# A change to a kernel

A Trainium2 kernel in raw Bass. Each change is traced through the code before it is run; then its result is given, and at the end why.

## The inputs

From the reference program:

~~~python
D_MODEL = 2048
BATCH = 1
SEQ = 256
DEPTH = 2
DEC_BATCH = 8
DEC_SEQ = 4
PAST_LEN = 2048
PAGE_SIZE = 128
N_META = 16
POOL_WINDOWS = (2, 4, 8, 16)
N_POOL_GROUPS = len(POOL_WINDOWS)
POOL_GROUP = D_MODEL // N_POOL_GROUPS
POOL_STATE = max(POOL_WINDOWS) - 1
HEAD_SIZE = 64
N_HEADS = D_MODEL // HEAD_SIZE
DECAY_LORA = max(32, int(round(1.8 * D_MODEL ** 0.5 / 32)) * 32)
AAA_LORA = max(32, int(round(1.8 * D_MODEL ** 0.5 / 32)) * 32)
MV_LORA = max(32, int(round(1.3 * D_MODEL ** 0.5 / 32)) * 32)
GATE_LORA = max(32, int(round(0.6 * D_MODEL ** 0.8 / 32)) * 32)
D_FF = ((8 * D_MODEL // 3 + 127) // 128) * 128
CONV_WIDTH = 3
N_POOL_LAYERS = (DEPTH + 1) // 2
N_RWKV_LAYERS = DEPTH // 2
NORM_EPS = 1e-6
GN_EPS = 64e-5
kernel_name = "poolformer_rwkv7_convffn_hybrid_step"
~~~

The reference program's inputs, by name, type and shape:

~~~text
x_prompt: float32 [1, 256, 2048]
x_sample: float32 [8, 4, 2048]
state_pool: float32 [1, 8, 15, 2048]
state_rwkv_shift: float32 [1, 8, 2048]
state_rwkv_wkv: float32 [1, 8, 32, 64, 64]
state_ffn_conv: float32 [2, 8, 2, 11008]
meta_tokens: float32 [16, 2048]
norm_mix: float32 [2, 2048]
norm_ffn: float32 [2, 2048]
norm_out: float32 [2048]
pool_w: float32 [1, 4, 512, 512]
pool_scale: float32 [1, 2048]
rwkv_mu: float32 [1, 6, 2048]
rwkv_wr: float32 [1, 2048, 2048]
rwkv_wk: float32 [1, 2048, 2048]
rwkv_wv: float32 [1, 2048, 2048]
rwkv_wo: float32 [1, 2048, 2048]
rwkv_w0: float32 [1, 2048]
rwkv_w1: float32 [1, 2048, 96]
rwkv_w2: float32 [1, 96, 2048]
rwkv_a0: float32 [1, 2048]
rwkv_a1: float32 [1, 2048, 96]
rwkv_a2: float32 [1, 96, 2048]
rwkv_v0: float32 [0, 2048]
rwkv_v1: float32 [0, 2048, 64]
rwkv_v2: float32 [0, 64, 2048]
rwkv_g1: float32 [1, 2048, 256]
rwkv_g2: float32 [1, 256, 2048]
rwkv_kk: float32 [1, 2048]
rwkv_ka: float32 [1, 2048]
rwkv_rk: float32 [1, 32, 64]
rwkv_lnw: float32 [1, 2048]
rwkv_lnb: float32 [1, 2048]
ffn_w_in: float32 [2, 2048, 11008]
ffn_conv_w: float32 [2, 3, 11008]
ffn_conv_b: float32 [2, 11008]
ffn_w_out: float32 [2, 5504, 2048]
~~~

## The kernel

This version passes the check below. Parts that the changes do not touch are left out, as marked.

~~~python
import math
import numpy as np
import concourse.bass as bass
from concourse import mybir
D = 2048
N_META, SEQ = 16, 256
PROMPT = N_META + SEQ
NSEQ, TSAMPLE = 8, 4
TOK = PROMPT + NSEQ * TSAMPLE
KT = D // 128
D_FF = 5504
FT = D_FF // 128
# ... lines 13 to 16 left out
PAIRS = HEADS // 2
C = 64
CHUNKS = 5
PADTOK = C * CHUNKS
PITCH = 320
TAIL = 4 * C
# ... lines 23 to 27 left out
KEPT = TOK - N_META
# ... lines 29 to 31 left out
NORM_EPS = 1e-6
# ... lines 33 to 51 left out
FIRST, COUNT = {}, {}
# ... lines 53 to 60 left out
NPAR = 16 * len(PCOL)
# ... lines 62 to 66 left out
def constants():
# ... lines 68 to 71 left out
    row = np.arange(128) % 64
# ... lines 73 to 92 left out
def ds(i, n=1):
    return slice(i, i + n) if isinstance(i, int) else bass.ds(i, n)
class Steps:
    def __init__(self, eng, sem):
        self.eng, self.sem, self.base, self.off = eng, sem, 0, 0
    def done(self, ins):
# ... lines 99 to 106 left out
    def leave(self, count):
        assert self.off == self.per, (self.off, self.per)
        self.base, self.off = self.start + self.per * count, 0
def build(nc, W_all, L2_all, xT, params, ffnpar, consts, pool_st, shift_st, wkv_st, conv_st,
# ... lines 111 to 121 left out
    WHI = [sb(f"whi{q}", [128, 8 * 128], f32r) for q in range(4)]
    WLO = [sb(f"wlo{q}", [128, 8 * 128], f32r) for q in range(4)]
# ... lines 124 to 131 left out
    PAR = sb("par", [128, NPAR])
# ... lines 133 to 136 left out
    squares, sumsq, meansq, rnorm = [sb(n, [128, TOK]) for n in ("squares", "sumsq", "meansq", "rnorm")]
    ones = sb("ones", [128, 128])
    at_mix = list(top)
    mix = [sb(f"mix{i}", [128, TOK]) for i in range(4)]
# ... lines 141 to 151 left out
    AHI = sb("act_hi", [128, 16, PITCH], f32r, at=at)[:, :, 0:TOK]
    ALO = sb("act_lo", [128, 16, PITCH], f32r, at=at)[:, :, 0:TOK]
# ... lines 154 to 158 left out
    ulast = sb("ulast", [128, 2 * FT, 18], at=at)
# ... lines 160 to 164 left out
    OHI = sb("o_hi", [128, KT, TOK], f32r, at=[at_k])[:, :, ROW0:]
# ... lines 166 to 169 left out
    xx = sb("xx", [128, KT, TOK], at=at)
    shprev = sb("shift_prev", [128, KT, NSEQ], at=at)
    shlast = sb("shift_last", [128, KT, 9], at=at)
    OLO = sb("o_lo", [128, KT, TOK], f32r, at=list(at_h))[:, :, ROW0:]
    v_all = sb("v_all", [128, KT, TOK], at=at_h)
    AR = [sb(f"ar{i}", [128, 2, PADTOK], at=at_hh) for i in range(2)]
    TK = [[sb(f"tok_{n}{i}", [128, CHUNKS, C], at=at_hh) for n in "bkv"] for i in range(2)]
    GR = [sb(f"gram{i}", [128, CHUNKS, 2, 2, C], at=at_hh) for i in range(2)]
    X = [sb(f"inv{i}", [128, 2, CHUNKS, C], at=at_hh) for i in range(2)]
# ... lines 179 to 187 left out
    BR, KR, VR = [sb(n, [128, PADTOK], at=at_x) for n in ("b_rows", "k_rows", "v_rows")]
# ... lines 189 to 191 left out
    SAX, VX = sb("sax", [128, 9, C], at=at_mix), sb("vx", [128, 9, C], at=at_mix)
# ... lines 193 to 196 left out
    bank = [nc.alloc_psum_tensor(f"bank{i}", [128, 512], f32).ap() for i in range(8)]
# ... lines 198 to 200 left out
    def par(name, m):
        return PAR[:, ds(PCOL[name] + m)]
    eye = con("eye")
    mm_ = nc.tensor.matmul
    def sem(name):
# ... lines 206 to 221 stand in the diff
    prefix_set = [sem(f"prefix_set{i}") for i in range(2)]
    conv_ready = [sem(f"conv_ready{i}") for i in range(2)]
    l2_loaded = [sem(f"l2_loaded{i}") for i in range(2)]
    vec_step, act_step, pool_step = sem("vec_step"), sem("act_step"), sem("pool_step")
    RSEMS = """lora_mm gate_mm kksum_mm bonus_mm trans_mm gram_mm gates_ready kp_ready kksq_ready kkroot
# ... lines 227 to 229 left out
        sout_ready stk_ready trans_bk_mm var_mm var_ready gnroot scaled affine out_ready wkv_stored kkmax_ready z_left ta_ready kr_ready pool_gate act_gate summed""".split()
    (lora_mm, gate_mm, kksum_mm, bonus_mm, trans_mm, gram_mm, gates_ready, kp_ready, kksq_ready, kkroot,
# ... lines 232 to 235 left out
     kkmax_ready, z_left, ta_ready, kr_ready, pool_gate, act_gate, summed) = [sem(n) for n in RSEMS]
    xset_ready = [sem(f"xset_ready{z}") for z in range(2)]
    s0_loaded = [sem(f"s0_loaded{i}") for i in range(2)]
    FIRST_STAGE = -2
    LV = 5
    TAIL_LV = 3
    X_BEFORE = [0, 16, 64, 80, 128]
    OUT_X = {"out00": 16, "out01": 32, "out02": 48, "o": 64, "out10": 80, "out11": 96, "out12": 112}
    H_BEFORE = {"ffn0": 0, "mu2": 16, "mu1": 32, "mu4": 48, "mu5": 64, "mu3": 80, "mu0": 96, "o": 112, "ffn1": 128}
# ... lines 245 to 250 stand in the diff
            return [("r", n)] if phase == "v" and n < 8 else []
        if n < 8:
            return [("w", n)]
        if 10 <= n < 18:
            return [("a", n - 10)]
        if 18 <= n < 24:
            return [("g", p) for p in ((0, 1), (2,), (3,), (4, 5), (6,), (7,))[n - 18]]
        return [("v", n - 28)] if 28 <= n < 36 else []
    def b_read(m, tile):
        half = 3 + tile // 8
        return {"a": 4 * (G["kl"] + W_GROUP) + half, "g": 4 * (G["kl"] + A_GROUP) + half,
# ... lines 262 to 271 stand in the diff
        for s in range(grp + 1):
            d = 1 << s
            dst = win[s % 2]
            n += d
            link(tt(dst[:, :, n:PS0], src[:, :, n:PS0], src[:, :, n - d:PS0 - d], ALU.add))
# ... lines 277 to 280 left out
    def state_windows(tt, grp, link):
# ... lines 282 to 301 left out
    def pipeline(iteration, loop, steps=None, per=0):
# ... lines 303 to 321 left out
    G = FIRST
# ... lines 323 to 340 left out
    with nc.Block() as block:
        @block.sync
        def _(sp):
            def load_group(G_, name, behind=wlo_ready):
                sizes = SIZES[name]
                for q in range(4):
                    if behind is not None:
                        sp.wait_ge(behind, 4 * G_ + (q - 3))
                    sp.dma_start(RAW[q][:, 0:sizes[q] * 128], W_all[4 * G_ + q, :, 0:sizes[q] * 128])\
                        .then_inc(raw_loaded[q], 16)
            def load_rest(name, first=1):
                with sp.Fori(0, COUNT[name] - first) as g:
                    load_group(G[name] + first + g, name)
# ... lines 354 to 363 left out
            def mlp_loads(layer):
                first = f"in{layer}0"
                load_group(G[first], first, wlo_ready if layer else None)
                if layer == 0:
                    sp.wait_ge(pdiff_ready, 4)
                    sp.wait_ge(news_kept, 1)
                    sp.dma_start(pool_out, pext[:, :, PROMPT:]).then_inc(pool_stored, 16)
                    sp.wait_ge(pool_stored, 16)
                    sp.wait_ge(unit_used, end("pool"))
                else:
                    sp.wait_ge(x_done, X_BEFORE[3])
                    sp.wait_ge(wkv_stored, 16 * PAIRS)
                load_mlp(layer)
                load_rest(first)
                for s in range(3):
                    if s:
                        load_rest(f"in{layer}{s}", 0)
                    load_rest(f"out{layer}{s}", 0)
            mlp_loads(0)
            load_group(G["kl"], "kl")
            sp.wait_ge(ulast_saved, 2 * FT + 1)
            sp.dma_start(conv_out[0], ulast).then_inc(conv0_stored, 16)
            sp.wait_ge(conv0_stored, 16)
            sp.dma_start(shprev, shift_st).then_inc(shift_loaded, 16)
            sp.wait_ge(x_done, OUT_X["o"])
            sp.dma_start(x_spill, x).then_inc(spilled, 16)
            sp.wait_ge(shlast_ready, 1)
            sp.dma_start(shift_out, shlast).then_inc(shift_stored, 16)
            load_rest("kl")
            load_rest("v", 0)
            load_rest("r", 0)
            load_group(G["o"], "o")
# ... lines 396 to 410 left out
            with sp.Fori(0, PAIRS // 2 - 2) as g:
# ... lines 412 to 416 left out
            load_group(G["o"] + 1, "o")
            sp.wait_ge(gg_ready, PAIRS)
            sp.wait_ge(pend_ready, PAIRS)
            sp.dma_start(x[:, 0:KT // 2, :], x_spill[:, 0:KT // 2, :]).then_inc(refilled, 16)
            pair_io(PAIRS, 0, weights=False, states=False)
            sp.wait_ge(out_ready, PAIRS)
            sp.wait_ge(wkv_stored, 16 * PAIRS)
            sp.dma_start(x[:, KT // 2:, :], x_spill[:, KT // 2:, :]).then_inc(refilled, 16)
            load_rest("o", 2)
            mlp_loads(1)
            sp.wait_ge(ulast_saved, 4 * FT + 1)
# ... lines 428 to 434 stand in the diff
        def _(pe):
            def three(acc, wh, wl, xh, xl, first, last):
                mm_(acc, wh, xh, start=first, stop=False)
                mm_(acc, wh, xl, start=False, stop=False)
                return mm_(acc, wl, xh, start=False, stop=last)
            def accumulate(G_, ab, name, hi, lo, free=True, rows=None):
                sizes = SIZES[name][2 * ab:2 * ab + 2]
                for i in range(2):
# ... lines 443 to 446 left out
                    for j in range(sizes[i]):
# ... lines 448 to 451 left out
                        mm = three(bank[ab][:, 0:hi.shape[2]], WHI[q][:, w], WLO[q][:, w], hi[:, k, :], lo[:, k, :],
                                   k == 0, k == sum(sizes) - 1)
                    mm.then_inc(unit_used, 1)
            def both(G_, hi, lo, rows):
# ... lines 456 to 459 left out
                for k in range(KT):
# ... lines 461 to 463 left out
                    for ab in range(2):
                        q, w = 2 * ab + k // 8, slice(128 * (k % 8), 128 * (k % 8) + 128)
                        mm = three(bank[ab][:, 0:hi.shape[2]], WHI[q][:, w], WLO[q][:, w], hi[:, k, :], lo[:, k, :],
                                   k == 0, k == KT - 1)
                        if k == 7 and ab == 0:
                            mm.then_inc(unit_used, 1)
                        if k == KT - 1:
                            mm.then_inc(unit_used, 1 + ab)
            def run(name, hi, lo, rows=None, start=0):
                if rows is not None and rows[0] is h_ready and not name.startswith("in"):
                    both(G[name], hi, lo, rows)
                    start = 1
                elif rows is not None:
                    accumulate(G[name], 0, name, hi, lo, rows=rows)
                    if name in ("in00", "in10"):
                        norm_sum(1 + 2 * int(name[2]))
                    accumulate(G[name], 1, name, hi, lo)
                    start = 1
                with pe.Fori(0, COUNT[name] - start) as g:
                    for ab in range(2):
                        accumulate(G[name] + start + g, ab, name, hi, lo)
# ... lines 485 to 491 stand in the diff
                mm_(bank[7][:, 0:TOK], ones, mix[k % 4], start=k == 0, stop=k == KT - 1).then_inc(sq_used, 1)
            for g in range(2):
                pe.wait_ge(pw_loaded[g], 16)
                for q in range(4):
                    grp = 2 * g + q // 2
                    pe.wait_ge(pdiff_ready, grp + 1)
                    if g:
                        pe.wait_ge(pool_evac, 2 * q + 2)
                    for i in range(2):
                        for c in range(4):
# ... lines 502 to 508 stand in the diff
            def mlp(layer):
                for s in range(3):
                    run(f"in{layer}{s}", *((HHI1, HLO1) if layer else (HHI, HLO)),
                        (h_ready, H_BEFORE[f"ffn{layer}"]) if s == 0 else None)
                    run(f"out{layer}{s}", *((AHI1, ALO1) if layer else (AHI, ALO)), (act_ready, FT * layer + SEG0[s]))
            mlp(0)
            norm_sum(2)
            for g in range(COUNT["kl"]):
                if g in (0, G_GROUP):
                    m = KL[2 * g][0]
                    both(G["kl"] + g, *operand(m), (h_ready, H_BEFORE[MIXES[m]]))
# ... lines 520 to 527 left out
            def heads(out, weights, moving, start=True, stop=True):
                for a in range(2):
                    r = slice(HS * a, HS * a + HS)
                    mm = mm_(out(r), weights(r), moving(r), start=start, stop=stop, skip_group_check=True)
# ... lines 532 to 534 left out
            def turned(dst, src):
                for c in range(CHUNKS):
                    mm = heads(lambda r: dst[r, C * c:C * c + C], lambda r: src[r, C * c:C * c + C], lambda r: eye[r, :])
                return mm
            early_done = [0]
            def early_o(upto):
                for u in range(early_done[0], upto):
                    k, ab = divmod(u, 2)
                    if u == 0:
                        pe.wait_ge(wlo_ready, 4 * G["o"] + 4)
# ... lines 545 to 549 left out
                    mm = three(bank[4 + ab][:, 0:ROWS1], WHI[q][:, w], WLO[q][:, w], OHI[:, k, :], OLO[:, k, :], k == 0, k == KT - 1)
                    if k == 7 and ab == 0:
                        mm.then_inc(unit_used, 1)
                    if k == KT - 1:
                        mm.then_inc(unit_used, 1 + ab)
                early_done[0] = upto
            def iteration(t, par, operands=True, inverse=True, chain=True):
                n, m, j = t + 1, 1 - par, t - 1
                last = not inverse and not operands and chain
                def t1_products(l, z):
# ... lines 560 to 567 left out
                    for i, c in enumerate(level_chunks(l, z)):
                        mm = heads(lambda r: bank[2 + z][r, C * i:C * i + C], lambda r: GR[par][r, c, 0, 1, :],
                                   lambda r: X[par][r, 0, c, :])
                    mm.then_inc(t1_mm, 1)
                def update_products(l, z):
# ... lines 573 to 578 left out
                    for i, c in enumerate(cs):
# ... lines 580 to 582 left out
                        mm = heads(lambda r: bank[4 + z][r, at:at + C], lambda r: T1[r, c, :], lambda r: X[par][r, 1, c, :])
                    mm.then_inc(xup_mm, 1)
                def stored_states():
                    pe.wait_ge(s0_loaded[m], by_parity(j, m))
                    pe.wait_ge(tok_vec, made(t + 1))
                    for b in range(NSEQ):
                        a, z = TAILP + TSAMPLE * b, TAILP + TSAMPLE * (b + 1)
                        mm = heads(lambda r: bank[0][r, TAIL:TAIL + 2 * C].rearrange("p (w t) -> p w t", w=2)[:, :, a:z],
# ... lines 591 to 594 left out
                def rows_of_state(c):
# ... lines 596 to 605 left out
                    if c < CHUNKS - 1:
                        mm = heads(lambda r: bank[1][r, 0:C], lambda r: AR[m][r, 1, C * c:C * c + C], lambda r: SS[r, :], start=False)
                    else:
                        heads(lambda r: bank[1][r, 0:C], lambda r: AT[m][r, :], lambda r: SS[r, :], start=False, stop=False)
                        mm = heads(lambda r: bank[1][r, 0:C], lambda r: S0A[r, :], lambda r: eye[r, :], start=False)
                    mm.then_inc(rhs_mm, 1)
                def early_products(c):
# ... lines 613 to 619 left out
                    if c:
                        w = C if c < CHUNKS - 1 else TAILP
                        mm = heads(lambda r: y(r, w), lambda r: SS[r, :], lambda r: AR[m][r, 0, C * c:C * c + w], start=False)
# ... lines 623 to 627 left out
                def late_products(c):
# ... lines 629 to 631 left out
                    mm = heads(lambda r: bank[0][r, C * c:C * c + C], lambda r: SA[r, :], lambda r: GR[m][r, c, 0, 0, :], start=False)
# ... lines 633 to 665 left out
                if operands:
# ... lines 667 to 676 left out
                    for c in range(4):
                        mm = gram(bank[4], 2 * C * c, KR, c)
                    mm.then_inc(gram_mm, 1)
# ... lines 680 to 703 left out
                if chain:
                    pe.wait_ge(sax_ready, j + 1)
                    pe.wait_ge(vx_ready, j + 1)
                    for lo, hi, dst in ((1, 9, bank[1][:, 0:NSEQ * C]), (0, 1, bank[3][:, 4 * C:5 * C])):
# ... lines 708 to 710 left out
                        mm = heads(lambda r: dst[r], lambda r: TK[m][1][r, CHUNKS - 1, :], lambda r: VX[r, lo:hi, :], start=False)
                    mm.then_inc(fin_mm, 1)
# ... lines 713 to 717 left out
                if operands:
# ... lines 719 to 723 left out
                    mm_(bank[7][:, 0:TOK], L2[m][:, 384:512], hidden[:, 3, :], start=False, stop=True).then_inc(gate_mm, 1)
            pe.wait_ge(in_loaded, 16)
            pe.wait_ge(hid_ready, 4)
            pe.wait_ge(a_free, G["o"] - 2)
            pe.wait_ge(b_free, G["o"] - 2)
# ... lines 729 to 732 left out
            for ab in range(2):
                accumulate(G["o"] + 1, ab, "o", OHI, OLO, free=False)
# ... lines 735 to 738 left out
        def _(act):
            steps = Steps(act, act_step)
            activation = nc.scalar.activation
            def split(G_, name, q):
                n = SIZES[name][q] * 128
                act.wait_ge(raw_loaded[q], 16 * G_ - 16)
# ... lines 745 to 754 stand in the diff
                act.wait_ge(unit_used, free)
                def four_tiles(k):
                    for i in range(4):
                        act.wait_ge(mix_ready, n0 + 4 * k + (i + 1))
                        activation(hi[:, 4 * k + i, :], src(4 * k + i, i)[:, row:], ACT.Copy).then_inc(hhi_ready, 1)
# ... lines 760 to 762 left out
                with act.Fori(0, KT // 4 - 1) as k:
                    four_tiles(k + 1)
            mixed = lambda k, i: mix[i]
            def residual_rows(layer, lo, hi):
                for k in range(lo, hi):
                    act.wait_ge(x_done, X_BEFORE[1 + 2 * layer] - KT + k + 1)
                    if layer == 0:
                        act.wait_ge(unit_used, 2 * (k // 4) + 2)
                    activation((HHI, HHI1)[layer][:, k, :], x[:, k, ROW0 if layer else 0:], ACT.Copy,
                               scale=par(f"ffn{layer}", k)).then_inc(hhi_ready, 1)
            def two_rows(m, p):
                hi, n0, row = operand(m)[0], H_BEFORE[MIXES[m]], first_row(m)
# ... lines 775 to 778 left out
                for k in (2 * p, 2 * p + 1):
                    act.wait_ge(mix_ready, n0 + k + 1)
                    activation(hi[:, k, :], mix[k % 4][:, row:], ACT.Copy).then_inc(hhi_ready, 1)
            def up(G_, i, n, j, layer):
# ... lines 783 to 789 left out
                if i == 1:
# ... lines 791 to 793 left out
                    activation((AHI, AHI1)[layer][:, j_local[0], :], act_f[:, 0:kept], ACT.Copy).then_inc(acthi_ready, 1)
            j_local = [0]
            def evac(name, G_, i, g):
# ... lines 797 to 800 left out
                elif name in "rv":
# ... lines 802 to 805 left out
                    row = first_row(name)
                    activation(dst[:, 2 * g + i, row:], bank[i][:, 0:TOK - row], ACT.Copy).then_inc((a_free, b_free)[i], 1)
                elif name == "kl":
# ... lines 809 to 811 left out
                    if m == "k":
                        activation(k_all[:, col, :], src, ACT.Copy).then_inc(free, 1)
                    elif m == "w":
                        activation(hidden[:, 0, :], src, ACT.Tanh).then_inc(free, 1)
                    elif m == "a":
                        activation(hidden[:, 1, :], src, ACT.Copy).then_inc(free, 1)
                    else:
                        activation(hidden[:, 2 + col, :], src, ACT.Tanh, scale=0.5).then_inc(free, 1)
            def iteration(t, par_, operands=True, inverse=True, chain=True, finish=True, outputs=True):
# ... lines 821 to 828 left out
                def output_row():
                    act.wait_ge(out_ready, t - 2)
                    activation(OHI[:, t - 3, :], r_all[:, t - 3, ROW0:], ACT.Copy).then_inc(hhi_ready, 1)
# ... lines 832 to 885 left out
                if chain:
# ... lines 887 to 889 left out
                    activation(SQ, YY[m], ACT.Square).then_inc(ycsq_ready, 1)
# ... lines 891 to 893 left out
                if chain:
                    act.wait_ge(var_mm, j + 1)
                    activation(SD, bank[7][:, 0:TOK], ACT.Ln, scale=1.0 / HS, bias=GN_EPS).then_inc(var_ready, 1)
                    if not ahead(t) and inverse:
                        activation(scrap[:, t - PAIRS + 2:t - PAIRS + 3], ones[:, 0:1], ACT.Exp)
                if ahead(t):
                    steps.wait()
                    activation(TC[:, 0:TOK], TC[:, 0:TOK], ACT.Exp, scale=-0.5, bias=0.5 * math.log(LN_SCALE))\
                        .then_inc(kkroot, 1)
                if operands:
# ... lines 904 to 908 left out
                    act.sem_inc(act_gate, 1)
                    activation(k_all[:, n, :], bank[7][:, 0:TOK], ACT.Copy).then_inc(gg_ready, 1)
            decay_bias = 0.5 * DECAY_SCALE
            def square(k):
                activation(mix[k % 4], x[:, k, :], ACT.Square).then_inc(squared, 1)
            def square_pooled(k):
                act.wait_ge(x_done, k + 1)
                if k >= 4:
                    act.wait_ge(sq_done, k - 3)
                square(k)
            def scaled_x(k):
                activation(xg[:, k, :], x[:, k, :], ACT.Copy, scale=par("mix0", k)).then_inc(xg_ready, 1)
            act.wait_ge(ones_set, 1)
            activation(meansq[:, 0:1], ones[:, 0:1], ACT.Sqrt)
            act.wait_ge(par_loaded, 16)
            for k in range(KT):
                act.wait_ge(x_loaded[k // 4], 16)
                if k >= 4:
                    act.wait_ge(sq_used, k - 3)
# ... lines 928 to 934 left out
            act.sem_inc(whi_ready, end("pool"))
# ... lines 936 to 938 left out
            act.wait_ge(sq_used, KT)
# ... lines 940 to 943 left out
            prev = None
            def transition(name):
# ... lines 946 to 950 left out
                elif name == "o":
                    act.wait_ge(chunk_clear, 1)
                    pipeline(iteration, act.Fori, steps, 1)
                    split(g0 + 1, "o", 0)
                    act.wait_ge(out_ready, PAIRS)
                    activation(OHI[:, PAIRS - 1, :], r_all[:, PAIRS - 1, ROW0:], ACT.Copy).then_inc(hhi_ready, 1)
            for name in NAMES[1:]:
                g0, n = G[name], COUNT[name]
                if prev:
# ... lines 960 to 971 stand in the diff
                    activation(shlast[:, :, 1:9], h[:, :, PROMPT + TSAMPLE - 1:TOK:TSAMPLE], ACT.Copy).then_inc(shlast_ready, 1)
                    split_rows("mu2", mixed, end("out02"))
                else:
                    transition(name)
                done = {"kl": n - 1, "v": 2, "o": 1}.get(name, 0)
                for g in range(done):
                    for q in range(1 if name == "o" else 0, 4):
                        split(g0 + 1 + g, name, q)
                        if q % 2:
# ... lines 981 to 993 stand in the diff
            steps = Steps(vec, vec_step)
            tt, ts, stt = nc.vector.tensor_tensor, nc.vector.tensor_scalar, nc.vector.scalar_tensor_tensor
            def link(ins):
                steps.done(ins)
                steps.wait()
            def split(G_, name, q):
                n = SIZES[name][q] * 128
# ... lines 1001 to 1011 stand in the diff
                def two_tiles(k, i):
                    for d in (2, 3):
                        if later(k) or i:
                            vec.wait_ge(h_ready, n0 + 4 * k + (i + d - 3))
                        make(4 * k + i + d, (i + d) % 4).then_inc(mix_ready, 1)
                    rests(k, i)
                def rests(k, i):
                    for d in (0, 1):
                        vec.wait_ge(hhi_ready, n0 + 4 * k + (i + d + 1))
                        tt(lo[:, 4 * k + i + d, :], src(4 * k + i + d, i + d)[:, row:], hi[:, 4 * k + i + d, :].bitcast(f32), ALU.subtract)\
# ... lines 1022 to 1041 left out
            def up_rows(name, G_, i, g):
# ... lines 1043 to 1048 left out
                vec.wait_ge(ulast_saved, 2 * n + 1)
                a, z = (0, PROMPT - ROW0) if layer else (2, PROMPT)
                tt(uext[i][:, a:a + z], bank[i][:, 0:z], rnorm[:, PROMPT - z:PROMPT], ALU.mult)
                tt(u_samples(uext[i], layer)[:, :, 2:], bank[i][:, z:z + NSEQ * TSAMPLE].rearrange("p (b e) -> p b e", b=NSEQ),
                   samples(rnorm), ALU.mult).then_inc(u_ready, 1)
                vec.wait_ge(u_ready, 2 * n + i + 1)
                vec.sem_inc((a_free, b_free)[i], 1)
            def mix_row(m, k, i):
                row = first_row(m)
                return stt(mix[i][:, row:], xx[:, k, row:], par(MIXES[m], k), h[:, k, row:], ALU.mult, ALU.add)
            def two_rows(m, p):
                hi, lo = operand(m)
                n0, row = H_BEFORE[MIXES[m]], first_row(m)
# ... lines 1062 to 1065 left out
                for k in (2 * p, 2 * p + 1):
                    vec.wait_ge(hhi_ready, n0 + k + 1)
                    tt(lo[:, k, :], mix[k % 4][:, row:], hi[:, k, :].bitcast(f32), ALU.subtract).then_inc(h_ready, 1)
                if p == 7:
                    vec.wait_ge(h_ready, n0 + KT)
            def evac(name, G_, i, g):
                if name.startswith("in"):
# ... lines 1073 to 1082 left out
                    if i == 1:
                        vec.wait_ge(silu_ready, n + 1)
                        vec.wait_ge(conv_ready[0], n + 2)
                        p, kept, hi, lo = (SEQ, KEPT, AHI1, ALO1) if layer else (PROMPT, TOK, AHI, ALO)
# ... lines 1087 to 1091 left out
                elif name.startswith("out") or name == "o":
                    vec.wait_ge(unit_used, 4 * G_ + 2 * i + 2)
                    m = 2 * g + i
                    row = first_row(name)
# ... lines 1096 to 1205 left out
            vec.sem_inc(wlo_ready, end("pool"))
# ... lines 1207 to 1212 left out
            def pooled_x(g, q):
                vec.wait_ge(unit_used, 4 * g + q + 1)
                for i in range(2):
# ... lines 1216 to 1219 left out
                    vec.sem_inc(x_done, 1)
# ... lines 1221 to 1259 left out
            prev = None
            for name in NAMES[1:]:
                g0, n = G[name], COUNT[name]
                if prev:
                    last = COUNT[prev] - 1
# ... lines 1265 to 1269 left out
                    up_rows(prev, g0 - 1, 1, last)
                    if name == "in10":
                        residual_rests(1, 0, 8)
                    evac(prev, g0 - 1, 1, last)
                    split(g0, name, 3)
                if name == "in00":
                    norm_scale(1)
                    vec.wait_ge(pool_stored, 16)
                elif name == "in10":
                    residual_rests(1, 8, KT)
                    norm_scale(3)
                elif name == "kl":
# ... lines 1282 to 1293 stand in the diff
                    pipeline(iteration, vec.Fori, steps, RSTEPS)
                    vec.wait_ge(affine, PAIRS)
                    last = PAIRS - 1
                    tt(YY[1], YY[1], r_all[:, last, :], ALU.add).then_inc(summed, 1)
                    vec.wait_ge(summed, 1)
                    tt(r_all[:, last, :], YY[1], k_all[:, last, :], ALU.mult).then_inc(out_ready, 1)
                    split(g0 + 1, "o", 0)
                    vec.wait_ge(hhi_ready, H_BEFORE["o"] + PAIRS)
                    rest_of_output(PAIRS - 1)
                    for q in range(1, 4):
                        split(g0 + 1, name, q)
# ... lines 1305 to 1307 left out
                done = {"kl": n - 1, "v": 2, "o": 1}.get(name, 0)
                for g in range(0 if name == "o" else done):
# ... lines 1310 to 1313 left out
                    if name == "kl" and g == G_GROUP + 1:
                        vec.wait_ge(a_free, g0 + G_GROUP + 1 - 2)
                        vec.wait_ge(b_free, g0 + G_GROUP + 1 - 2)
                        ts(hidden[:, 2:4, :], hidden[:, 2:4, :], 0.5, 0.5, ALU.mult, ALU.add).then_inc(hid_ready, 4)
                per = 2 if name.startswith("in") else 0
                if n > 1 + done:
                    with vec.Fori(done, n - 1) as g:
                        steps.enter(g, per)
                        for q in range(4):
                            split(g0 + 1 + g, name, q)
                            (evac if q % 2 else up_rows)(name, g0 + g, q // 2, g)
                    steps.leave(n - 1 - done)
                prev = name
# ... lines 1327 to 1336 stand in the diff
            def square_sums(i):
# ... lines 1338 to 1344 stand in the diff
                    row = NORM0[i]
                    steps.done(nc.gpsimd.tensor_tensor(squares[:, row:], x[:, k, row:], x[:, k, row:], ALU.mult))
                    steps.wait()
# ... lines 1348 to 1354 stand in the diff
                pool.wait_ge(ffn_loaded, 32 * (layer + 1))
                if layer == 0:
                    for i in range(2):
                        ins = nc.gpsimd.memset(uext[i][:, 0:2], 0.0)
                    steps.done(ins)
                    steps.wait()
                p = NPOS[layer]
                with pool.Fori(0, FT) as j:
                    n = FT * layer + j
                    for i in range(2):
                        col = FT * i + j
                        pool.wait_ge(conv_ready[i], n + 1)
                        nc.gpsimd.tensor_copy(u_samples(uext[i], layer)[:, :, 0:2],
                                              prefix[:, ds(col), :].rearrange("p o (b e) -> p (o b) e", b=NSEQ)).then_inc(prefix_set[i], 1)
                        pool.wait_ge(u_ready, 2 * n + i + 1)
                        nc.gpsimd.tensor_copy(ulast[:, ds(col), 0:2], uext[i][:, p:p + 2].rearrange("p (o b) -> p o b", o=1))
                        nc.gpsimd.tensor_copy(ulast[:, ds(col), 2:18].rearrange("p o (b e) -> p (o b) e", b=NSEQ),
                                              u_samples(uext[i], layer)[:, :, 4:6]).then_inc(ulast_saved, 1)
            pool.sem_inc(ulast_saved, 1)
            steps.done(nc.gpsimd.memset(pext[:, :, 0:POOL_STATE], 0.0))
            steps.wait()
            pool.sem_inc(pool_clear, 1)
            def pool_link(ins):
                steps.done(ins)
                steps.wait()
            pool.wait_ge(news_ready, 1)
            nc.gpsimd.tensor_copy(by_sample(pext[:, :, PS0:PEXT])[..., POOL_STATE:], by_sample(news)).then_inc(news_kept, 1)
            steps.done(nc.gpsimd.memset(sumsq, 0.0))
            steps.wait()
            for k in range(KT):
                pool.wait_ge(squared, KT + k + 1)
                steps.done(nc.gpsimd.tensor_tensor(sumsq, sumsq, mix[k % 4], ALU.add))
                steps.wait()
                pool.sem_inc(sq_done, 1)
            mlp_rows(0)
# ... lines 1390 to 1396 stand in the diff
            pool_link(nc.gpsimd.memset(ZD, 0.0))
            for z in (ZD[:, 0:PROMPT:C], ZD[:, PROMPT:TOK:TSAMPLE]):
                nc.gpsimd.memset(z, 1.0)
            pool.wait_ge(unit_used, end("v"))
            for t in (r_all[:, :, 0:ROW0], *[b[:, TOK:] for b in (DEC, PIN, KP, VR)]):
# ... lines 1402 to 1405 left out
            steps.done(ins)
            steps.wait()
            pool.sem_inc(chunk_clear, 1)
            pool.wait_ge(b_free, G["o"] - 2)
# ... lines 1410 to 1413 left out
            def iteration(t, par_, operands=True, inverse=True, chain=True, finish=True, outputs=True):
# ... lines 1415 to 1419 left out
                if inverse:
# ... lines 1421 to 1423 left out
                    pool.sem_inc(pool_gate, 1)
# ... lines 1425 to 1432 left out
                if finish and chain:
                    pool.wait_ge(affine, t - 1)
                    steps.done(nc.gpsimd.tensor_tensor(YY[par_], YY[par_], r_all[:, t - 2, :], ALU.add))
                    steps.wait()
# ... lines 1437 to 1450 left out
def lay_out(v):
# ... lines 1452 to 1491 left out
    par = np.stack(vecs).reshape(len(vecs), KT, 128).transpose(2, 0, 1).reshape(128, NPAR)
# ... lines 1493 to 1507 left out
def kernel(**inputs):
# ... lines 1509 to 1514 left out
    ins = [nc.dram_tensor(n, arrays[n].shape, f32, kind="ExternalInput").ap() for n in INPUTS]
# ... lines 1516 to 1531 left out
~~~

## The check

Each version is built for the chip and then run in the instruction-level simulator with its race detector on. The run must end, and the outputs must be finite and agree with the reference within bounds. A version can fail by a data race, a semaphore race, a deadlock, NaN or inf, wrong values, a read of memory that it has not written, or a refusal by the build. The simulator fills memory that was never written with NaN and refuses most reads of bytes that still belong to an earlier tile.

## Change 1, to the kernel above

~~~diff
--- before.py
+++ after.py
@@ -206,16 +206,16 @@
         return nc.alloc_semaphore(name)
     raw_loaded = [sem(f"raw_loaded{q}") for q in range(4)]
     (whi_ready, wlo_ready, unit_used, a_free, b_free, in_loaded, pst_loaded, ffn_loaded, shift_loaded,
-     pool_stored, conv0_stored, shift_stored, stored, x_done, sq_done, sums_done, ms_done, root_done,
+     pool_stored, conv0_stored, shift_stored, stored, x_done, sq_done, sums_done, root_done,
      mix_ready, hhi_ready, h_ready, h0_ready, pdiff_ready, pool_evac,
      pool_clear, par_loaded, xg_ready, news_ready, news_kept, u_ready, c0_ready, silu_ready, gated, acthi_ready, act_ready, ulast_saved,
      hid_ready, spilled, refilled, chunk_clear, out_tile, shlast_ready) = [
         sem(n) for n in """whi_ready wlo_ready unit_used a_free b_free in_loaded pst_loaded ffn_loaded
-        shift_loaded pool_stored conv0_stored shift_stored stored x_done sq_done sums_done ms_done root_done
+        shift_loaded pool_stored conv0_stored shift_stored stored x_done sq_done sums_done root_done
         mix_ready hhi_ready h_ready h0_ready pdiff_ready pool_evac
         pool_clear par_loaded xg_ready news_ready news_kept u_ready c0_ready silu_ready gated acthi_ready act_ready ulast_saved
         hid_ready spilled refilled chunk_clear out_tile shlast_ready""".split()]
-    ones_set, xx_ready = sem("ones_set"), sem("xx_ready")
+    ones_set, xx_ready, xm_ready, sq_last = [sem(n) for n in ("ones_set", "xx_ready", "xm_ready", "sq_last")]
     x_loaded = [sem(f"x_loaded{i}") for i in range(4)]
     squared, sq_used, pw_loaded0 = [sem(n) for n in ("squared", "sq_used", "pw_loaded0")]
     pw_loaded = [pw_loaded0, sem("pw_loaded1")]
@@ -245,6 +245,8 @@
     MADE_BEFORE = {n: min(c, 112) for n, c in H_BEFORE.items() if n != "o"}
     MIXES = {"w": "mu1", "a": "mu4", "g": "mu5", "k": "mu2", "r": "mu0", "v": "mu3"}
     XX_SPLIT = 10
+    LAST_SQUARE = {2: 1, 4: 2}
+    SCALED = {"out02": ("mix1", 0, 2), "out12": ("out", N_META, 4)}
     def pairs_at(phase, g, q):
         n = 4 * g + q
         if phase != "kl":
@@ -262,10 +264,10 @@
                 "v": 4 * (G["kl"] + G_GROUP) + 4, "r": end("kl")}.get(m)
     def operand(m):
         return {"k": (HHI, HLO), "r": (HHI1, HLO1)}.get(m, (BHI, BLO))
-    def shifted(tt, ts, link, k0, k1):
+    def shifted(tt, negate, link, k0, k1):
         k = slice(k0, k1)
         tt(xx[:, k, 1:TOK], h[:, k, 0:TOK - 1], h[:, k, 1:TOK], ALU.subtract)
-        link(ts(xx[:, k, 0], h[:, k, 0], -1.0, None, ALU.mult))
+        link(negate(xx[:, k, 0], h[:, k, 0]))
         link(tt(xx[:, k, PROMPT:TOK:TSAMPLE], shprev[:, k, :], h[:, k, PROMPT:TOK:TSAMPLE], ALU.subtract))
     def prompt_windows(tt, grp, link):
         src, n = pext[:, 4 * grp:4 * grp + 4, :], 0
@@ -428,7 +430,7 @@
             sp.dma_start(conv_out[1], ulast).then_inc(stored, 16)
             with sp.Fori(0, KT // 2) as k:
                 sp.wait_ge(out_tile, 2 * k + 2)
-                sp.dma_start(yT[:, ds(2 * k, 2), :], x[:, ds(2 * k, 2), N_META:]).then_inc(stored, 16)
+                sp.dma_start(yT[:, ds(2 * k, 2), :], h[:, ds(2 * k, 2), N_META:]).then_inc(stored, 16)
             sp.wait_ge(stored, 16 * (KT // 2 + 1))
             sp.wait_ge(shift_stored, 16)
         @block.tensor
@@ -485,7 +487,12 @@
             def norm_sum(i):
                 pe.wait_ge(sq_done, KT * i)
                 live = slice(NORM0[i], TOK)
-                mm_(bank[7][:, live], ones, sumsq[:, live], start=True, stop=True).then_inc(sums_done, 1)
+                last = i in LAST_SQUARE
+                mm = mm_(bank[7][:, live], ones, sumsq[:, live], start=True, stop=not last)
+                if last:
+                    pe.wait_ge(sq_last, LAST_SQUARE[i])
+                    mm = mm_(bank[7][:, live], ones, mix[3][:, live], start=False, stop=True)
+                mm.then_inc(sums_done, 1)
             pe.wait_ge(ones_set, 1)
             for k in range(KT):
                 pe.wait_ge(squared, k + 1)
@@ -502,7 +509,7 @@
                             w = slice(128 * (4 * i + c), 128 * (4 * i + c) + 128)
                             k = 4 * grp + c
                             if g == 0 and q == 3 and i == 1 and c == 0:
-                                pe.wait_ge(ms_done, 1)
+                                pe.wait_ge(root_done, 1)
                             mm = mm_(bank[2 * q + i][:, 0:TOK], PW[:, 4 * g + q, w], pdiff_all[:, k, :], start=c == 0, stop=c == 3)
                     mm.then_inc(unit_used, 1)
             pe.wait_ge(pool_evac, 16)
@@ -745,10 +752,18 @@
                 if name != "in00" or not isinstance(G_, int) or G_ > G["in00"]:
                     act.wait_ge(unit_used, 4 * G_ + (q - 3))
                 activation(WHI[q][:, 0:n], RAW[q][:, 0:n], ACT.Copy).then_inc(whi_ready, 1)
+            def weighted_x(name, k):
+                key, row, i = SCALED[name]
+                act.wait_ge(x_done, OUT_X[name] + k + 1)
+                activation(h[:, ds(k), row:], x[:, ds(k), row:], ACT.Copy, scale=par(key, k)).then_inc(xm_ready, 1)
+            def last_square(name):
+                key, row, i = SCALED[name]
+                act.wait_ge(x_done, OUT_X[name] + KT)
+                activation(mix[3][:, row:], x[:, KT - 1, row:], ACT.Square).then_inc(sq_last, 1)
             def norm_root(i):
                 live = slice(NORM0[i], TOK)
-                act.wait_ge(ms_done, i + 1)
-                activation(rnorm[:, live], meansq[:, live], ACT.Sqrt).then_inc(root_done, 1)
+                act.wait_ge(*((sq_used, KT) if i == 0 else (sums_done, i)))
+                activation(rnorm[:, live], bank[7][:, live], ACT.Sqrt, scale=1.0 / D, bias=NORM_EPS).then_inc(root_done, 1)
             def split_rows(key, src, free, between=None):
                 hi, row = (HHI1, ROW0) if key == "mu0" else (HHI, 0)
                 n0 = MADE_BEFORE[key]
@@ -960,12 +975,20 @@
                     split(g0, name, 0)
                     split(g0, name, 1)
                     evac(prev, g0 - 1, 0, COUNT[prev] - 1)
+                    if name == "kl":
+                        activation(meansq[:, 1:2], ones[:, 0:1], ACT.Sqrt)
+                        weighted_x(prev, KT - 4)
+                        weighted_x(prev, KT - 3)
                     split(g0, name, 2)
                     evac(prev, g0 - 1, 1, COUNT[prev] - 1)
+                    if name == "kl":
+                        weighted_x(prev, KT - 2)
                     if name == "in10":
                         residual_rows(1, 0, 8)
                     split(g0, name, 3)
                 if name == "kl":
+                    last_square(prev)
+                    weighted_x(prev, KT - 1)
                     norm_root(2)
                     act.wait_ge(h0_ready, KT)
                     activation(shlast[:, :, 0:1], h[:, :, PROMPT - 1:PROMPT], ACT.Copy)
@@ -981,13 +1004,27 @@
                             evac(name, g0 + g, q // 2, g)
                         for m, p in pairs_at(name, g, q):
                             two_rows(m, p)
+                if name in SCALED:
+                    for q in range(4):
+                        split(g0 + 1, name, q)
+                    act.wait_ge(*((conv0_stored, 16) if name == "out02" else (stored, 16)))
+                    act.wait_ge(act_ready, FT * (1 if name == "out02" else 2))
+                    done = 1
                 if n > 1 + done:
                     with act.Fori(done, n - 1) as g:
                         for q in range(4):
                             split(g0 + 1 + g, name, q)
                             if q % 2:
                                 evac(name, g0 + g, q // 2, g)
+                        if name in SCALED:
+                            for d in range(2):
+                                weighted_x(name, 2 * g - 2 + d)
                 prev = name
+            activation(meansq[:, 2:3], ones[:, 0:1], ACT.Sqrt)
+            for k in range(KT - 4, KT - 1):
+                weighted_x(prev, k)
+            last_square(prev)
+            weighted_x(prev, KT - 1)
             norm_root(4)
         @block.vector
         def _(vec):
@@ -1001,11 +1038,12 @@
                 vec.wait_ge(whi_ready, 4 * G_ + q + 1)
                 tt(WLO[q][:, 0:n], RAW[q][:, 0:n], WHI[q][:, 0:n].bitcast(f32), ALU.subtract).then_inc(wlo_ready, 1)
             def norm_scale(i):
-                vec.wait_ge(*((sq_used, KT) if i == 0 else (sums_done, i)))
                 live = slice(NORM0[i], TOK)
-                ts(meansq[:, live], bank[7][:, live], 1.0 / D, NORM_EPS, ALU.mult, ALU.add).then_inc(ms_done, 1)
                 vec.wait_ge(root_done, i + 1)
                 link(nc.vector.reciprocal(rnorm[:, live], rnorm[:, live]))
+            def normed(lo, hi, row):
+                return tt(h[:, lo:hi, row:], h[:, lo:hi, row:],
+                          rnorm[:, row:].rearrange("p (o t) -> p o t", o=1).broadcast_to([128, hi - lo, TOK - row]), ALU.mult)
             def rest_rows(key, make, src, between=None):
                 n0 = H_BEFORE[key]
                 hi, lo, row = (HHI1, HLO1, ROW0) if key == "mu0" else (HHI, HLO, 0)
@@ -1282,12 +1320,11 @@
                     norm_scale(2)
                     vec.wait_ge(conv0_stored, 16)
                     vec.wait_ge(shift_loaded, 16)
-                    with vec.Fori(0, KT // 4) as k:
-                        for i in range(4):
-                            stt(h[:, 4 * k + i, :], x[:, 4 * k + i, :], par("mix1", 4 * k + i), rnorm, ALU.mult, ALU.mult)\
-                                .then_inc(h0_ready, 1)
+                    vec.wait_ge(xm_ready, KT)
+                    for k in range(0, KT, 4):
+                        normed(k, k + 4, 0).then_inc(h0_ready, 4)
                     vec.wait_ge(h0_ready, KT)
-                    shifted(tt, ts, link, 0, XX_SPLIT)
+                    shifted(tt, lambda out, a: stt(out, a, -2.0, a, ALU.mult, ALU.add), link, 0, XX_SPLIT)
                     rest_rows(MIXES["k"], lambda k, i: mix_row("k", k, i), mixed, lambda: vec.wait_ge(xx_ready, 1))
                 elif name == "o":
                     vec.wait_ge(chunk_clear, 1)
@@ -1327,10 +1364,9 @@
             for i in range(2):
                 evac(prev, GROUPS - 1, i, COUNT[prev] - 1)
             norm_scale(4)
-            with vec.Fori(0, KT // 4) as k:
-                for i in range(4):
-                    stt(x[:, 4 * k + i, N_META:], x[:, 4 * k + i, N_META:], par("out", 4 * k + i), rnorm[:, N_META:],
-                        ALU.mult, ALU.mult).then_inc(out_tile, 1)
+            vec.wait_ge(xm_ready, 2 * KT)
+            for lo, hi in ((0, 4), (4, 8), (8, 12), (12, 14), (14, 16)):
+                normed(lo, hi, N_META).then_inc(out_tile, hi - lo)
         @block.gpsimd
         def _(pool):
             steps = Steps(pool, pool_step)
@@ -1338,7 +1374,8 @@
                 if i > 1:
                     pool.wait_ge(sums_done, i - 1)
                 steps.done(nc.gpsimd.memset(sumsq, 0.0))
-                with pool.Fori(0, KT) as k:
+                tiles = KT - 1 if i in LAST_SQUARE else KT
+                with pool.Fori(0, tiles) as k:
                     steps.enter(k, 2)
                     pool.wait_ge(x_done, X_BEFORE[i] - KT + k + 1)
                     steps.wait()
@@ -1348,7 +1385,9 @@
                     steps.done(nc.gpsimd.tensor_tensor(sumsq[:, row:], sumsq[:, row:], squares[:, row:], ALU.add))
                     steps.wait()
                     pool.sem_inc(sq_done, 1)
-                steps.leave(KT)
+                steps.leave(tiles)
+                if tiles < KT:
+                    pool.sem_inc(sq_done, 1)
             def mlp_rows(layer):
                 if layer == 0:
                     pool.wait_ge(pool_stored, 16)
@@ -1390,7 +1429,7 @@
             square_sums(2)
             pool.wait_ge(h0_ready, KT)
             pool.wait_ge(shift_loaded, 16)
-            shifted(nc.gpsimd.tensor_tensor, nc.gpsimd.tensor_scalar, pool_link, XX_SPLIT, KT)
+            shifted(nc.gpsimd.tensor_tensor, lambda out, a: nc.gpsimd.tensor_scalar(out, a, -1.0, None, ALU.mult), pool_link, XX_SPLIT, KT)
             pool.sem_inc(xx_ready, 1)
             pool.wait_ge(h_ready, H_BEFORE["o"])
             pool.wait_ge(shift_stored, 16)
~~~

### Trace

Step 1, the hunks in order.
- Semaphores: `ms_done` goes; `xm_ready` and `sq_last` arrive.
- Constants `LAST_SQUARE`, `SCALED`.
- `shifted` takes a `negate` callable; it writes `xx[:, k, 0]`.
- SP: the `yT` store reads `h`, not `x`.
- PE `norm_sum`: for i = 2, 4 a second matmul from `mix[3]` into bank 7, after `sq_last`.
- PE pool products: the bank 7 wait is `root_done`.
- ACT: `weighted_x` writes `h`, `last_square` writes `mix[3]`, `norm_root` reads bank 7 into `rnorm`.
- ACT at the kl transition: `meansq[:, 1:2]` and scaled tiles KT-4 to KT-1.
- ACT loop: for "out02" and "out12" one group is split early, then waits on `conv0_stored` or `stored` and on `act_ready`; tail calls follow.
- DVE: `norm_scale` loses its `ts`; `normed` replaces the `stt` loops; the negation is an `stt`.
- Pool: `square_sums` runs KT-1 trips for i = 2, 4 with one extra `sq_done`; its negation stays a `tensor_scalar`.

Step 2, semaphore lists. The name tuple and the string each lose `ms_done` once, so the unpacking still matches. The two printed users of `ms_done`, PE's pool wait and `norm_root`, are both rewritten.

Step 3, `negate`. On DVE, `stt(out, a, -2.0, a, ALU.mult, ALU.add)` gives -2a + a = -a. Both tensor inputs are the same SBUF slice, so they start in one quadrant. On Pool the old operation is kept. The value is unchanged.

Step 4, `norm_root`. Can bank 7 be read by ACT while PE writes it? For i = 0 the wait is `sq_used` at KT, which is attached to the last accumulating matmul. For i > 0 it is `sums_done` at i, attached to the last matmul of `norm_sum`. The next bank 7 write in the pool products now waits for `root_done` at 1, raised by the reading activation itself. After norm 2, the kl products wait on `h_ready`, which follows `norm_scale(2)` and its `root_done`. Does the activation overwrite `rnorm` under a DVE reader? The earlier readers include `up_rows`, each followed by a wait on `u_ready` before DVE goes on, and `normed` at "kl", followed by a wait on `h0_ready`; the `x_done` increments that lead to the next `sums_done` come later on that queue. The ordering holds. The formula sqrt(sum/D + eps) is what the `ts` and Sqrt gave, and an immediate bias is used elsewhere (`bias=GN_EPS`).

Step 5, `norm_sum(2)`. Pool runs 15 trips, then `pool.sem_inc(sq_done, 1)` makes 16, so `sq_done` reaches KT * 2 for i = 2. The first matmul has `stop=False`. The second has `start=False` and the same columns, so by the Trainium skill's PSUM page it accumulates on bits that the first set. `sq_last` reaches 1 for norm 2 and 2 for norm 4, as `LAST_SQUARE` asks. `mix[3]` is next overwritten by DVE after `norm_scale(2)`, which lies behind `sums_done`.

Step 6, the trips of `weighted_x`. `n` is 8 for "out02": `evac` stores tile `m = 2 * g + i` and KT is 16. The Fori runs g from 1 to 6 and scales tiles 2g-2 and 2g-1: 0, 1 on the first trip, 4, 5 at g = 3, 10, 11 on the last. The transition adds 12 to 15. That makes 16 increments, matching `xm_ready` at KT. For the first trip, `x_done` at 48 + 2 needs DVE's evacuation of group 0, which DVE performs in its own loop before g = 1 or in it. The counts agree.

Step 7, the wait before that loop. ACT at "out02", with g0 = G["out02"], does `split(g0 + 1, name, q)` for q = 0 to 3 and then `act.wait_ge(*((conv0_stored, 16) ...))`. Who raises `conv0_stored`? The only printed increment is SP's `sp.dma_start(conv_out[0], ulast).then_inc(conv0_stored, 16)`. What must SP get past first? Its printed order is `mlp_loads(0)`, `load_group(G["kl"], "kl")`, the wait on `ulast_saved`, then that store. The diff's SP hunk changes only the `yT` line. The last load of `mlp_loads(0)` is `load_rest("out02", 0)`, all eight groups, each with `sp.wait_ge(behind, 4 * G_ + (q - 3))` on `wlo_ready`.

Step 8, running the queues with ACT standing at that wait.
- ACT has written WHI for groups up to g0+1, so `whi_ready` stands at 4(g0+2).
- DVE's split waits for `whi_ready` at 4G+q+1. It can finish g0+1, which takes `wlo_ready` to at most 4(g0+2).
- SP loading g0+2 needs 4(g0+2)-3 up to 4(g0+2). That passes.
- SP loading g0+3 at q = 0 needs 4(g0+3)-3 = 4(g0+2)+1. That takes WLO[0] of group g0+2, which needs WHI[0] of g0+2 from ACT.
- ACT's split of g0+2 stands in the Fori behind the `conv0_stored` wait.

So ACT waits for SP's store, SP waits for `wlo_ready`, DVE waits for `whi_ready`, and that waits for ACT. Does anything break the ring? DVE cannot raise `wlo_ready` without `whi_ready`. The store cannot overtake SP's pending wait, since it is a later instruction of the same stream. Nor does the slack of one group help: the store lies behind loads of g0+3 to g0+7 and of kl group 0, whose q = 3 needs 4 * G["kl"], that is every split of "out02". The ring closes on every schedule.

Step 9, the same for "out12". `stored` is first raised by `conv_out[1]`, which SP issues after `mlp_loads(1)`, which again holds all the "out12" loads. The same ring would close there, but it is never reached.

Step 10, the remaining places. The final `yT` store waits for `out_tile` at 2k+2, and `normed` adds 4, 4, 4, 2, 2, reaching 16, so the counts fit. Its broadcast of `rnorm` is a step-0 read of SBUF with both inputs on partition 0. Other tensors share the `h` region (`v_all`, `OLO`), and the lines that place `h`, `act_f` and `uext` are left out; whether the two ACT waits suffice for that sharing cannot be settled here, and it comes later than Step 8 for "out02".

Step 11, weighing. The renamed norm path, the split accumulation and the counts close. The ring of Step 8 is certain and is met in layer 0, at the second group of "out02". Nothing printed fails earlier. The forecast is a stall with ACT at `conv0_stored`, SP at `wlo_ready` and DVE at `whi_ready`.

Verdict before the run: it deadlocks (chance of passing: 4 in 100).

### Result

The version deadlocked.

~~~text
DeadlockException: Deadlock detected!
simulate(): machine quiescent with 6 timeline(s) still parked — deadlock:
  Core 0: DVE waits for ACT, ACT waits for SP, SP waits for DVE.
  The program has branches, so an instruction said to be still to come may never run.
  Core 0: DVE is stuck at I-14642 (TensorTensor, kernel.py:1039): whi_ready (Sem104) is 252 and must be >= 253. ACT I-11628 (Activation, kernel.py:754) would add 1, but comes 5 instructions after I-11610, where ACT is stuck; 131 more instructions would add to it.
  Core 0: ACT is stuck at I-11610 (EventSemaphore, just after kernel.py:754): conv0_stored (Sem114) is 0 and must be >= 16. SP I-475 (DMACopy, kernel.py:387) would add 16, but comes 16 instructions after I-17636, where SP is stuck.
  Core 0: SP is stuck at I-17636 (FusedRegOps, just before kernel.py:351): wlo_ready (Sem105) is 252 and must be >= 253. DVE I-14642 (TensorTensor, kernel.py:1039) adds 1 on each pass of its loop, and DVE is stuck in that loop at I-14642; 127 more instructions would add to it.
  Core 0: PE is stuck at I-2263 (RegisterAlu, just before kernel.py:439): wlo_ready (Sem105) is 252 and must be >= 253. DVE I-14642 (TensorTensor, kernel.py:1039) adds 1 on each pass of its loop, and DVE is stuck in that loop at I-14642; 127 more instructions would add to it.
  Core 0: PL is stuck at I-17924 (FusedRegOps, just before kernel.py:1383): x_done (Sem117) is 50 and must be >= 51. DVE I-14654 (TensorTensor, kernel.py:1135) adds 1 on each pass of its loop, and DVE is stuck in that loop at I-14642; 21 more instructions would add to it.
~~~

## Trying a fix

Steps 7 and 8 found this ring: ACT at `conv0_stored` 0 of 16, SP and DVE at `wlo_ready` and `whi_ready` 252 of 253. Step 9 names the twin on `stored`. Both `ulast` stores must be issued before SP loads the third group of "out02" or "out12".

~~~diff
--- before.py
+++ after.py
@@ -381,9 +381,13 @@
                     if s:
                         load_rest(f"in{layer}{s}", 0)
-                    load_rest(f"out{layer}{s}", 0)
+                    if s < 2:
+                        load_rest(f"out{layer}{s}", 0)
+                last = f"out{layer}2"
+                load_group(G[last], last)
+                sp.wait_ge(ulast_saved, 2 * FT * (layer + 1) + 1)
+                sp.dma_start(conv_out[layer], ulast).then_inc((conv0_stored, stored)[layer], 16)
+                load_rest(last)
             mlp_loads(0)
             load_group(G["kl"], "kl")
-            sp.wait_ge(ulast_saved, 2 * FT + 1)
-            sp.dma_start(conv_out[0], ulast).then_inc(conv0_stored, 16)
             sp.wait_ge(conv0_stored, 16)
             sp.dma_start(shprev, shift_st).then_inc(shift_loaded, 16)
@@ -427,6 +431,4 @@
             load_rest("o", 2)
             mlp_loads(1)
-            sp.wait_ge(ulast_saved, 4 * FT + 1)
-            sp.dma_start(conv_out[1], ulast).then_inc(stored, 16)
             with sp.Fori(0, KT // 2) as k:
                 sp.wait_ge(out_tile, 2 * k + 2)
~~~

The last `ulast` rows need only the previous group and at most the first group of "out02" or "out12", both loaded before SP's new wait. The store then precedes every later load, so ACT's wait can end. The counts stay 2 * FT + 1 and 4 * FT + 1, and later `stored` increments follow ACT's wait through `xm_ready` and `out_tile`. The risk is the unprinted placement of `h`: if it overlaps a tensor that PE still reads, a race hidden by the stall will show. Chance of passing: 77 in 100.

The patched version passed the check.

The run confirms that issuing both stores earlier ends the stall, with ACT's waits kept; it was not run on a chip, and neither layer's hunk was tested alone. "before SP loads the third group" is too early: Step 8 lets g0+2 through, so the fourth group's load is the limit. The patch cures the fault, layer 1 included, and gives up loading the second and third groups before the store. That the last `ulast` rows need no later load rests partly on left-out lines.

## Why change 1 failed

The code decides the case: each engine runs its stream in order, and no other printed increment of `conv0_stored` exists. Before the change SP had the same order, but DVE waited for `conv0_stored` only under "kl", after every "out02" split, and the printed wait on `stored` was SP's own at the end. A chip would hang too (not run); the Trainium skill's page on debugging hangs names unsatisfiable semaphore waits as a cause.

The trace in hindsight. Step 8 decided it.

Step 2 is false in "The two printed users of `ms_done`": there are three printed uses, since the removed `ts` in `norm_scale` carried `.then_inc(ms_done, 1)`; the diff removes it too.

Step 9's layer-1 ring was not reached in the failing run. The patched version does not have it, because there the layer-1 store also precedes `load_rest(last)`.

Step 10 left open what shares the bytes of `h`, resting on left-out lines. The patched version keeps these ACT waits and `normed` and passed the check, so the simulator found no fault there; it was not run on a chip.

To carry over. When a wait on a store's semaphore is added to an engine or moved earlier on it, list what the store's issuing queue must pass first, and check that none of those waits needs, directly or through another engine, work placed behind that wait.
